# A change to a kernel

A Trainium2 kernel in raw Bass. Each change is traced through the code before it is run; then its result is given, and at the end why.

## The inputs

From the reference program:

~~~python
D_MODEL = 1024
BATCH = 1
SEQ = 512
DEPTH = 1
MEM_LEN = 256
N_ATT_HEADS = 8
ATT_HEAD_DIM = 64
ATT_WIDTH = N_ATT_HEADS * ATT_HEAD_DIM
N_RWKV_HEADS = 8
RWKV_HEAD_DIM = 64
RWKV_WIDTH = N_RWKV_HEADS * RWKV_HEAD_DIM
MIX_WIDTH = ATT_WIDTH + RWKV_WIDTH
MOBA_BLOCK = 256
MOBA_TOP_BLOCKS = 3
MOBA_Q_CHUNK = 16
DECAY_LORA = 64
ICLR_LORA = 64
VRES_LORA = 32
GATE_LORA = 128
RWKV_GN_EPS = 64e-5
N_MEM_HEADS = 4
MEM_HEAD_DIM = D_MODEL // N_MEM_HEADS
N_EXPERTS = 32
N_EXPERT_GROUPS = 8
EXPERTS_PER_GROUP = N_EXPERTS // N_EXPERT_GROUPS
TOP_K = 2
D_EXPERT = 512
MOE_ROW_BLOCK = 128
LN_EPS = 1e-5
RMS_EPS = 1e-6
NEG_INF = -1e30
DEEPNORM_ALPHA = (2 * DEPTH) ** 0.25
DEEPNORM_BETA = (8 * DEPTH) ** -0.25
SHIFT_COLS = 3 * RWKV_WIDTH + DECAY_LORA + ICLR_LORA + GATE_LORA
IN_COLS = 3 * ATT_WIDTH + SHIFT_COLS
RWKV_SPLITS = (RWKV_WIDTH, 2 * RWKV_WIDTH, 3 * RWKV_WIDTH, 3 * RWKV_WIDTH + DECAY_LORA, 3 * RWKV_WIDTH + DECAY_LORA + ICLR_LORA)
~~~

The reference program's inputs, by name, type and shape:

~~~text
x: float32 [1, 512, 1024]
mem: float32 [1, 256, 1024]
w_in: float32 [1, 1024, 3328]
w_in_vres: float32 [0, 1024, 32]
mu_shift: float32 [1, 1792]
mu_vres: float32 [0, 32]
w0: float32 [1, 512]
w_decay_up: float32 [1, 64, 512]
a0: float32 [1, 512]
w_iclr_up: float32 [1, 64, 512]
v0: float32 [0, 512]
w_vres_up: float32 [0, 32, 512]
w_gate_up: float32 [1, 128, 512]
k_k: float32 [1, 512]
k_a: float32 [1, 512]
r_k: float32 [1, 8, 64]
lnx_g: float32 [1, 512]
lnx_b: float32 [1, 512]
attn_out_g: float32 [1, 512]
w_out: float32 [1, 1024, 1024]
w_mem_q: float32 [1, 1024, 1024]
w_mem_kv: float32 [1, 1024, 2048]
w_mem_o: float32 [1, 1024, 1024]
w_router: float32 [1024, 32]
b_router: float32 [32]
w_exp_gate: float32 [1, 32, 1024, 512]
w_exp_up: float32 [1, 32, 1024, 512]
w_exp_down: float32 [1, 32, 512, 1024]
ln_g: float32 [1, 3, 1024]
ln_b: float32 [1, 3, 1024]
~~~

## The kernel

This version passes the check below. Parts that the changes do not touch are left out, as marked.

~~~python
from contextlib import ExitStack
import concourse.bass as bass
from concourse import mybir
ALU = mybir.AluOpType
ACT = mybir.ActivationFunctionType
F32 = mybir.dt.float32
I32 = mybir.dt.int32
U32 = mybir.dt.uint32
AX_X = mybir.AxisListType.X
P = 128
S = 512
D = 1024
KT = D // P
NT = S // P
# ... lines 15 to 24 left out
NE = 32
NGRP = 8
EPG = NE // NGRP
DE = 512
FT = DE // P
CAP = 64
WARM = 8
UNREAD = (26, 6, 8)
TOP_K = 2
# ... lines 34 to 49 left out
def hybrid_decoder_trunk(nc, x, x_t, mem_t, params, w_in, w_decay_up, w_iclr_up, w_gate_up, w_out, w_mem_q, w_mem_kv, w_mem_o, w_router,
                         b_router, w_exp_gate, w_exp_up, w_exp_down, ln_g, ln_b, out):
    ctx = ExitStack()
    with ctx:
        def sb(name, shape, dt=F32):
            return ctx.enter_context(nc.sbuf_tensor(name, shape, dt))
        def sem(name):
            return ctx.enter_context(nc.semaphore(name))
# ... lines 58 to 61 left out
        dve_step, act_step, pool_step = sem("dve_step"), sem("act_step"), sem("pool_step")
        steps = {"dve": 0, "act": 0, "pool": 0}
        def link(eng, ins):
            name, step = {id(nc.vector): ("dve", dve_step), id(nc.scalar): ("act", act_step),
                          id(nc.gpsimd): ("pool", pool_step)}[id(eng)]
            steps[name] += 1
            ins.then_inc(step, 1)
            eng.wait_ge(step, steps[name])
        tpair = ctx.enter_context(nc.psum_tensor("tpair", [P, 2, 512], F32))
        cpair = ctx.enter_context(nc.psum_tensor("cpair", [P, 2, 512], F32))
        bank = ([tpair[:, i, :] for i in range(2)] + [cpair[:, i, :] for i in range(2)]
                + [ctx.enter_context(nc.psum_tensor(f"bank{i}", [P, 512], F32)) for i in range(4, 8)])
        ident = sb("ident", [P, P])
        blkones = sb("blkones", [P, P])
# ... lines 76 to 101 left out
        half = [slice(0, 64), slice(64, 128)]
# ... lines 103 to 118 left out
        w_here = [sem(f"w_here{i}") for i in range(3)]
# ... lines 120 to 130 left out
        class Norm:
            def __init__(self, i):
                self.i = i
                self.here, self.added, self.var_done, self.rooted, self.centred, self.shifted = (
                    sem(f"ln{i}_{n}") for n in ("here", "added", "var_done", "rooted", "centred", "shifted"))
# ... lines 136 to 152 left out
            def root(self, act, t):
                act.wait_ge(self.var_done, t + 1)
                nc.scalar.activation(rstd[:, t:t + 1], rstd[:, t:t + 1], ACT.Sqrt).then_inc(self.rooted, 1)
# ... lines 156 to 162 left out
        x_back, wo_full, wo_read = sem("x_back"), sem("wo_full"), n1.added
        t1_full, t1_act, t1_dve = sem("t1_full"), sem("t1_act"), sem("t1_dve")
        x1T = arT
        A = ExitStack()
        with A:
# ... lines 168 to 181 left out
            with A1:
# ... lines 183 to 220 left out
                    return tile_of(vf, j) if kind == "V" else {"K": kf, "R": rf}[kind][:, j, :]
# ... lines 222 to 228 left out
                with nc.Block() as block:
# ... lines 230 to 326 left out
                    def _(act):
# ... lines 328 to 333 left out
                        for n, (kind, j) in enumerate(jobs):
# ... lines 335 to 369 left out
                            if kind == "nrm":
                                act.wait_ge(nrm_read, j + 1)
                                nc.scalar.activation(sq[:, j, :], sq[:, j, :], ACT.Sqrt).then_inc(rt_done, 1)
# ... lines 373 to 419 left out
                                nc.vector.scalar_tensor_tensor(d, chunked(z) if kind == "V" else z, cols[:, i:i + 1], d,
                                                               ALU.mult, ALU.add).then_inc(shifted, 1)
# ... lines 422 to 435 left out
            with A2:
# ... lines 437 to 552 left out
                with nc.Block() as block:
# ... lines 554 to 589 left out
                    def _(pe):
# ... lines 591 to 733 left out
                        def turned(m):
                            q, j = UNITS[m]
                            for hp in range(2):
                                job = ("turn", m, hp)
                                pe.wait_ge(p_norm, 2 * m + hp + 1)
                                quick_wait_room(pe, job)
                                for k in range(q + 1):
                                    last = nc.tensor.transpose(quick_bank(job)[:, k * P:(k + 1) * P],
                                                               pr[:, m % 2, hp, k * P:(k + 1) * P], ident[:, :])
                                last.then_inc(quick_done(job), 1)
# ... lines 744 to 811 left out
                        def tokens(t):
                            pe.wait_ge(n1.shifted, t + 1)
                            for hf in range(2):
                                job = ("x1T", t, hf)
                                quick_wait_room(pe, job)
                                for k in range(4):
                                    last = nc.tensor.transpose(quick_bank(job)[:, k * P:(k + 1) * P],
                                                               x1[:, t, 4 * hf + k:D:KT], ident[:, :])
                                last.then_inc(quick_done(job), 1)
# ... lines 821 to 873 left out
                    def _(act):
# ... lines 875 to 903 left out
                        def group_root(c):
                            act.wait_ge(gv_done, c + 1)
                            nc.scalar.activation(gv[:, c % 2, :], gv[:, c % 2, :], ACT.Sqrt).then_inc(gsq_done, 1)
# ... lines 907 to 917 left out
                        def turned(m):
                            q, j = UNITS[m]
                            for hp in range(2):
                                nk, job = (q + 1) * P, ("turn", m, hp)
                                quick_wait_full(act, job)
                                copy(prT[:, hp, 0:nk], quick_bank(job)[:, 0:nk]).then_inc(quick_free(job), 1)
# ... lines 924 to 932 left out
                        def heads_root(q):
                            act.wait_ge(ov_done, q + 1)
                            nc.scalar.activation(orm[:, :], orm[:, :], ACT.Sqrt).then_inc(osr_done, 1)
# ... lines 936 to 954 left out
                        def tokens(t):
                            for hf in range(2):
                                job = ("x1T", t, hf)
                                quick_wait_full(act, job)
                                copy(x1T[:, 4 * hf:4 * hf + 4, t * P:(t + 1) * P],
                                     quick_bank(job)[:, :].rearrange("p (k s) -> p k s", k=4)).then_inc(quick_free(job), 1)
# ... lines 961 to 1000 left out
                    def _(dve):
                        V = nc.vector
                        def masked(n):
                            dve.wait_ge(t_full, 7 * n + 1)
                            V.tensor_tensor(gg[:, n % 2, :, :, 1:5, :].rearrange("q h p k c -> q h p (k c)"),
                                            tpair[:, :, :].rearrange("q h (p c) -> q h p c", p=2),
                                            mask[:, :, :, :, :].rearrange("q p b a t -> q p (b a t)").unsqueeze(1)
                                            .to_broadcast([P, 2, 2, 4 * CH]), ALU.mult).then_inc(t_dve, 1)
                        def first_level(n):
                            dve.wait_ge(t_full, 7 * n + 2)
                            V.tensor_tensor(pcb[:, 0, :, :, :, :].rearrange("q g p s c -> q g (p s c)"),
                                            tpair[:, :, 0:384],
                                            base3[:, :, :, :].rearrange("q p s c -> q (p s c)").unsqueeze(1)
                                            .to_broadcast([P, 2, 384]), ALU.add).then_inc(t_dve, 1)
# ... lines 1015 to 1020 left out
                        def transition(n):
                            dve.wait_ge(a0_full, n + 1)
                            V.tensor_tensor(a0b[:, :, :, :].rearrange("q h p c -> q h (p c)"), tpair[:, :, 384:512],
                                            maskT[:, 0:2, :].rearrange("q a t -> q (a t)").unsqueeze(1)
                                            .to_broadcast([P, 2, 2 * CH]), ALU.mult).then_inc(a0_done, 1)
# ... lines 1026 to 1191 left out
        class Lists:
            KEPT = 905
            def __init__(self, flat):
                self.kept = flat[:, 0:self.KEPT]
                self.sel_rows = flat[:, 0:768].rearrange("p (k t f e) -> p k t f e", k=TOP_K, t=NT, f=3)
                self.caps, self.place, self.row_off = flat[:, 768:896], flat[:, 896:904], flat[:, 904:905]
                self.hit = flat[:, 1024:2048].rearrange("p (r c) -> p r c", c=2 * CAP)
                self.counts, self.thresholds = flat[:, 912:944], flat[:, 944:944 + S // CAP - 1]
                self.blk_f, self.most_f = flat[:, 952:952 + S // CAP - 1], flat[:, 960:961]
        more_i = sb("more_i", [P, 1], I32)
        lists_at = sb("lists", [P, SLOT // 2])
        ls = Lists(lists_at)
        stats = lists_at[:, 964:964 + 12 * NT].rearrange("p (t h i) -> p t h i", t=NT, h=2)
        kept_rows = nc.dram_tensor("kept_rows", (P, Lists.KEPT), F32, kind="Internal").ap()
        lists_out, lists_back, asked = sem("lists_out"), sem("lists_back"), sem("asked")
        tabs = sb("tabs", [P, NE, 4], I32)
        hits_done, tab_full, tabs_done = sem("hits_done"), sem("tab_full"), sem("tabs_done")
        place_down, tokens_known = sem("place_down"), sem("tokens_known")
        xg_here = [sem(f"xg_here{s}") for s in range(2)]
        xgt = sb("xgt", [P, 2, D])
        xg, xrow = xgt[:, 0, :], xgt[:, 1, :].rearrange("p (b c) -> p b c", b=2)
# ... lines 1213 to 1218 left out
        def token_columns(pe, ls, blk):
            for k in range(TOP_K):
                pe.wait_ge(hits_done, blk * TOP_K + (k + 1))
                for t in range(NT):
                    last = nc.tensor.matmul(bank[6][0:CAP, 0:NE], ls.hit[:, k * NT + t, 0:CAP], ls.sel_rows[:, k, t, 0, :],
                                            start=(k == 0 and t == 0), stop=(k == TOP_K - 1 and t == NT - 1))
            last.then_inc(tab_full, 1)
        def row_and_gate_columns(pe, ls):
            for k in range(TOP_K):
                for t in range(NT):
                    last = nc.tensor.matmul(bank[7][:, 0:2 * NE], ls.hit[:, k * NT + t, :],
# ... lines 1230 to 1239 stand in the diff
                                    ALU.mult)
            nc.vector.tensor_copy(tabs[:, :, 2].bitcast(F32), bank[7][:, NE:2 * NE]).then_inc(tabs_done, 1)
        HALF = SLOT // 2
        LAST = NE - 1
# ... lines 1244 to 1252 left out
        place_in = [sem(f"place_in{i}") for i in range(NPL)]
# ... lines 1254 to 1264 left out
        def piece(e, i, h):
            return places[number[e, i, h] % NPL]
# ... lines 1267 to 1272 left out
        with B:
# ... lines 1274 to 1276 left out
            qm_full, qm_read = sem("qm_full"), sem("qm_read")
# ... lines 1278 to 1284 left out
            ms_full, ms_max, mp_done, mp_norm = sem("ms_full"), sem("ms_max"), sem("mp_done"), sem("mp_norm")
            mpt_full, mpt_read, mo_full, mo_read = sem("mpt_full"), sem("mpt_read"), sem("mo_full"), sem("mo_read")
            mu_ = [(h, t) for h in range(MH) for t in range(NT)]
            turned = ((bank[2], bank[3]), (bank[4], bank[7]))
# ... lines 1289 to 1303 left out
            oh = sB("oh", [P, 3, NT, NE])
# ... lines 1305 to 1313 left out
            mo2_full = sem("mo2_full")
            route_consts = sem("route_consts")
            router_here, xs_out = sem("router_here"), sem("xs_out")
            t2_full, t2_act, t2_dve = sem("t2_full"), sem("t2_act"), sem("t2_dve")
            lg_full, lg_read, lt_full, aff_done = sem("lg_full"), sem("lg_read"), sem("lt_full"), sem("aff_done")
            oh_both, gates_done = sem("oh_both"), sem("gates_done")
            oh_done, rk_full, ids_done = sem("oh_done"), sem("rk_full"), sem("ids_done")
            flat = "p a b -> p (a b)"
        PE_LAST = (LAST - 1, LAST)
        extra = sb("extra", [P, HALF])
        places += [extra[:, :], lists_at[:, :]]
        halfp, gatec, eps, nmean = blkones[:, 0:2], blkones[:, 2:3], blkones[:, 3:4], blkones[:, 4:4 + NT]
        coefc = blkones[:, 10:11]
        tokc, rowc = blkones[:, 8:9].bitcast(I32), blkones[:, 9:10].bitcast(I32)
        total = blkones[:, 16:16 + 3 * NT].rearrange("p (t i) -> p t i", t=NT)
        xgT = sb("xgT", [P, KT, CAP])
        hs = sb("hs", [P, DE])
        hb, sil = hs[0:CAP, :], hs[CAP:P, :]
        hT = sb("hT", [P, 2, FT, CAP])
        ye = sb("ye", [P, 2, DE])
        comb = ye[:, :, :].rearrange("p a (t c) -> p a t c", t=NT)
# ... lines 1335 to 1341 stand in the diff
        sil_done, h_done = sem("sil_done"), sem("h_done")
        ht_full, ht_read, y_scaled = sem("ht_full"), sem("ht_read"), sem("y_scaled")
        comb_done, comb_full, comb_read = sem("comb_done"), sem("comb_full"), sem("comb_read")
        y_read, acc_full = [sem(f"y_read{i}") for i in range(NT)], sem("acc_full")
        mean_done, square_done, rows_sum = sem("mean_done"), sem("square_done"), sem("rows_sum")
        out_done = sem("out_done")
        f_end, f_cols, f_x, f_out = sem("f_end"), sem("f_cols"), sem("f_x"), sem("f_out")
        f_w = [sem(f"f_w{i}") for i in range(3)]
        f_t, f_xt, f_gu, f_sil, f_h = sem("f_t"), sem("f_xt"), sem("f_gu"), sem("f_sil"), sem("f_h")
        f_ht, f_hr, f_y, f_ys, f_xr = sem("f_ht"), sem("f_hr"), sem("f_y"), sem("f_ys"), sem("f_xr")
        both = (0, 1)
# ... lines 1353 to 1365 stand in the diff
        def down_read(eng, e):
            eng.wait_ge(w_read, read_at[e, DN, 1])
        def rows_out(eng):
            for s in range(2):
                eng.wait_ge(y_out[s], 16 * (LAST - 1) // 2)
        def further_blocks(eng, before, body):
            n = eng.value_load(more_i[0:1, 0:1], min_val=0, max_val=S // CAP - 1)
# ... lines 1373 to 1379 left out
        with nc.Block() as block:
            @block.sync
            def _(sp):
                def memory():
# ... lines 1384 to 1386 left out
                        load_piece(sp, n)
                    load_group(sp, GMO + 1, (qm_full, 4))
# ... lines 1389 to 1394 stand in the diff
                    sp.dma_start(wr[:, :, :], w_router.rearrange("(p k) n -> p k n", k=KT)).then_inc(router_here, 16)
                    sp.dma_start(brb[:, :], b_router.rearrange("(a n) -> a n", a=1).to_broadcast([P, NE]))\
# ... lines 1397 to 1422 left out
                def experts():
# ... lines 1424 to 1428 left out
                    sp.dma_start(kept_rows[:, :], ls.kept).then_inc(lists_out, 16)
# ... lines 1430 to 1434 left out
                    for n in range(NPL, len(stream)):
                        e, i, h = stream[n - NPL]
                        sp.wait_ge(w_read, read_at[e, DN if i == 2 else GU, h])
                        piece_here(sp, n - 4)
                        load_piece(sp, n)
                    def before():
                        down_read(sp, LAST - 2)
                        sp.dma_start(ls2.kept, kept_rows[:, :]).then_inc(lists_back, 16)
                    def body(blk):
                        with sp.Fori(0, NE) as e:
                            sp.wait_ge(f_end, turn_of(blk, e))
                            for i in range(3):
                                for h in range(2):
                                    sp.dma_start(further_piece(i, h), expert_w[i][e][:, h * HALF:(h + 1) * HALF])\
# ... lines 1449 to 1455 stand in the diff
                        if t == 2:
                            for h, src in enumerate((ln_g, ln_b)):
                                sp.dma_start(ln3[:, h, :], src[0, 2:3, :].to_broadcast([P, D])).then_inc(n3.here, 16)
                        sp.dma_start(yb[t], y_v[t * P:(t + 1) * P, :, :]).then_inc(y_read[t], 16)
                    for t in range(NT):
                        sp.wait_ge(n3.shifted, t + 1)
                        sp.dma_start(out[0, t * P:(t + 1) * P, :], ob[t]).then_inc(out_done, 16)
                    sp.wait_ge(out_done, 16 * NT)
                memory()
                routing()
                experts()
# ... lines 1467 to 1472 stand in the diff
                                         channel_multiplier=2, allow_small_or_imprecise_dtypes=True))
                    link(pool, pool.iota(ls.caps[:, :], pattern=[[0, 2], [1, CAP]], base=0, channel_multiplier=0,
                                         allow_small_or_imprecise_dtypes=True))
                    link(pool, pool.memset(ls.row_off[0:CAP, :], 2.0 * OFF))
                    link(pool, pool.memset(ls.row_off[CAP:P, :], 2.0 * OFF + 1.0))
                    link(pool, pool.tensor_tensor(ident4[:, :], ident[:, 0:NE], ident[:, NE:2 * NE], ALU.add))
                    link(pool, pool.tensor_tensor(ident4[:, :], ident4[:, :], ident[:, 2 * NE:3 * NE], ALU.add))
# ... lines 1480 to 1495 left out
                    pool.tensor_tensor(ls.sel_rows[:, :, :, 1, :], oh[:, 0:TOP_K, :, :],
                                       rowv[:, :, :].unsqueeze(3).to_broadcast(wide), ALU.mult).then_inc(ids_done, 1)
# ... lines 1498 to 1504 left out
                    pool.tensor_tensor(blkones[:, 15:16], blkones[:, 14:15], blkones[:, 14:15], ALU.add).then_inc(asked, 1)
                def experts():
# ... lines 1507 to 1509 left out
                    zero_i, one_f = halfp[:, 0:1].bitcast(I32), halfp[:, 1:2]
# ... lines 1511 to 1517 left out
                    def scatter(idx, src):
                        return pool.indirect_dma_start(y_rows[:, :], bass.IndirectOffsetOnAxis(idx.bitcast(U32), 0),
                                                       src, None, bounds_check=below(TOP_K * S * 2), oob_is_err=False)
                    def rows_in(e):
                        pool.wait_ge(xgt_full, e - 1)
                        pool.wait_ge(x_done, 2 * (e - 1))
                        gather(xg[half[e % 2], :], tabs[0:CAP, e, 0:1]).then_inc(xg_here[e % 2], 16)
                    gather(xg[half[1], :], tabs[0:CAP, 1, 0:1]).then_inc(xg_here[1], 16)
                    pool.wait_ge(tabs_done, 1)
# ... lines 1527 to 1532 stand in the diff
                        scatter(tabs[:, e, 1:2], ye[:, e % 2, :]).then_inc(y_out[e % 2], 16)
                    def before():
                        pool.wait_ge(xgt_full, LAST - 1)
                        pool.wait_ge(set_done, 2)
                        rows_out(pool)
                    def body(blk):
                        with pool.Fori(0, NE) as e:
# ... lines 1540 to 1550 stand in the diff
                            pool.wait_ge(f_ys, g)
                            scatter(rowc[:, :], ye[:, 0, :]).then_inc(f_out, 16)
# ... lines 1553 to 1561 stand in the diff
            def _(pe):
                def product(h):
                    pe.wait_ge(mpt_read, 2 * h + 2)
# ... lines 1565 to 1578 left out
                def memory():
                    def tokens(t):
                        pe.wait_ge(n1.shifted, t + 1)
                        for hf in range(2):
                            for k in range(4):
                                c = 4 * hf + k
                                last = nc.tensor.transpose(bank[2 * t + hf][:, k * P:(k + 1) * P],
                                                           x1[:, t, c:D:KT], ident[:, :])
                            last.then_inc(t1_full, 1)
# ... lines 1588 to 1643 left out
                def routing():
                    def tokens(t):
                        pe.wait_ge(n2.shifted, t + 1)
                        for hf in range(2):
                            for k in range(4):
                                c = 4 * hf + k
                                last = nc.tensor.transpose(bank[2 * t + hf][:, k * P:(k + 1) * P],
                                                           x1[:, t, c:D:KT], ident[:, :])
                            last.then_inc(t2_full, 1)
# ... lines 1653 to 1713 left out
                def experts():
# ... lines 1715 to 1718 left out
                    def turned_tokens(src, rows):
                        for k in range(KT):
                            last = turn(bank[0][:, k * CAP:(k + 1) * CAP], src[rows, k:D:KT], rows, k == 0)
                        return last
                    def turned_hidden():
# ... lines 1724 to 1734 stand in the diff
                    def down_terms(b, ht, w, h):
                        for j in range(FT // 2):
                            k = h * FT // 2 + j
                            for m in both:
                                o = j * D + m * 512
                                last = nc.tensor.matmul(bank[b][m * CAP:(m + 1) * CAP, :], ht[:, k, :],
                                                        w(2, h)[:, o:o + 512], start=(k == 0), stop=(k == FT - 1))
                        return last
                    def tokens(e):
                        pe.wait_ge(xg_here[e % 2], 16 * (e // 2 + 1))
                        turned_tokens(xg, half[e % 2]).then_inc(xgt_full, 1)
                    def gate_up(e, h):
# ... lines 1747 to 1753 stand in the diff
                    def down(e):
                        pe.wait_ge(ht_read, e + 1)
                        if e and e < LAST:
                            pe.wait_ge(y_scaled, e)
                        for h in range(2):
                            piece_here(pe, number[e, 2, h])
                            down_terms(5 if e < LAST else 0, hT[:, e % 2, :, :], lambda i, h: piece(e, i, h), h)\
                                .then_inc(w_read, 1)
                    def tables_turned():
                        pe.wait_ge(comb_done, 1)
                        for a in range(2):
                            for t in range(NT):
                                last = nc.tensor.transpose(bank[6 + a][:, t * P:(t + 1) * P], comb[:, a, t, :], ident[:, :])
                        last.then_inc(comb_full, 1)
                    tokens(0)
                    for e in range(LAST - 1):
                        gate_up(e, 0)
# ... lines 1771 to 1782 stand in the diff
                        with pe.Fori(0, NE) as e:
                            g = turn_of(blk, e)
                            pe.wait_ge(f_x, g * 16)
                            turned_tokens(xf, half[0]).then_inc(f_t, 1)
# ... lines 1787 to 1794 stand in the diff
                            pe.wait_ge(f_w[2], g * 32)
                            down_terms(5, hT[:, 0, :, :], further_piece, 0)
# ... lines 1797 to 1812 stand in the diff
                        else:
                            pe.wait_ge(rows_sum, t)
                        for hf in range(2):
                            for k in range(TOP_K if t == 2 else 1):
# ... lines 1817 to 1820 left out
                    def combined(t, a, alone):
                        for hf in range(2):
                            c = slice(hf * CAP, (hf + 1) * CAP)
                            last = nc.tensor.matmul(bank[acc[t][hf]][:, :], combT[c, a, t * P:(t + 1) * P],
                                                    ye[c, a, :], start=(a == 0), stop=(a == 1 and alone))
                        return last
                    pe.wait_ge(comb_read, 2)
# ... lines 1828 to 1833 stand in the diff
                    for t in (2, 3):
                        combined(t, 0, False)
# ... lines 1836 to 1842 left out
            def _(act):
                def memory():
                    def tokens(b):
                        t, hf = divmod(b, 2)
                        act.wait_ge(t1_full, b - 3)
                        nc.scalar.activation(x1T[:, 4 * hf:4 * hf + 4, t * P:(t + 1) * P],
                                             bank[b][:, :].rearrange("p (k s) -> p k s", k=4),
                                             ACT.Copy).then_inc(t1_act, 1)
# ... lines 1851 to 1859 left out
                    def query(n):
                        act.wait_ge(qm_full, n + 1)
                        nc.scalar.activation(qmT[:, q_order[n], :], bank[q_order[n]][:, :], ACT.Copy).then_inc(qm_read, 1)
                    for n in range(5):
                        query(n)
                    for n in range(len(mu_) + 3):
# ... lines 1866 to 1875 left out
                        if n >= NT + 2 and (n - NT - 2) % NT == 0:
                            h = (n - NT - 2) // NT
                            for m in range(MT):
# ... lines 1879 to 1881 left out
                                nc.scalar.activation(pmT[:, h % 2, m, :], turned[h % 2][m][:, :], ACT.Copy)\
# ... lines 1883 to 1885 left out
                    out(MH - 1)
                def routing():
# ... lines 1888 to 1893 stand in the diff
                    for t in range(NT - 1):
                        n2.root(act, t)
                        if t == 2:
                            tokens(0)
                            tokens(1)
# ... lines 1899 to 1904 left out
                    nc.scalar.activation(lg[:, 0:(NT - 1) * P], bank[0][:, 0:(NT - 1) * P], ACT.Copy).then_inc(lg_read, 1)
                    tokens(2 * (NT - 1))
                    act.wait_ge(lt_full, 1)
                    nc.scalar.activation(sa[:, 1, 0:NT - 1, :].rearrange("p t e -> p (t e)"),
                                         bank[1][:, 0:(NT - 1) * NE], ACT.Sigmoid).then_inc(aff_done, 1)
                    act.wait_ge(lt_full, 2)
                    nc.scalar.activation(sa[:, 1, NT - 1, :], bank[3][:, (NT - 1) * NE:P],
                                         ACT.Sigmoid).then_inc(aff_done, 1)
# ... lines 1913 to 1919 stand in the diff
                        nc.scalar.activation(sil, bank[1 + e % 3][0:CAP, :], ACT.Silu).then_inc(sil_done, 1)
                    def first_rows(e):
                        if e >= 2:
                            act.wait_ge(y_scaled, e - 1)
# ... lines 1924 to 1934 stand in the diff
                    for e in range(LAST - 1):
                        silu(e)
                        if e == 0:
# ... lines 1938 to 1974 stand in the diff
                                act.wait_ge(acc_full, 2 * t + hf - 1)
                                nc.scalar.activation(x3[t][:, hf * 512:(hf + 1) * 512], bank[acc[t][hf]][:, :], ACT.Copy,
                                                     accum_out=total[:, t, hf:hf + 1]).then_inc(copied, 1)
                        act.wait_ge(mean_done, t + 1)
                        nc.scalar.activation(spare[:, t % 2, :], x3[t], ACT.Square, bias=nmean[:, t:t + 1],
# ... lines 1980 to 1987 left out
            def _(dve):
# ... lines 1989 to 2009 left out
                def routing():
# ... lines 2011 to 2064 left out
                    for k, done in ((2, oh_done), (0, oh_both), (1, oh_both)):
                        V.tensor_tensor(oh[:, k, :, :].rearrange("p t (g i) -> p t g i", i=EPG),
                                        gsel.unsqueeze(3).to_broadcast(g4),
# ... lines 2068 to 2073 stand in the diff
                                              .to_broadcast(wide), ALU.mult))
                    link(dve, V.tensor_reduce(ls.place[:, :], ohr[:, :, :, :].rearrange("p k t e -> p (k t) e"), AX_X,
                                              ALU.add))
                    slots_of(dve, ls)
                    link(dve, V.tensor_tensor(w4[:, :, :, :].rearrange("p k t i -> p k (t i)"),
# ... lines 2079 to 2085 stand in the diff
                    link(dve, V.reciprocal(wsel[:, 2, :], wsel[:, 2, :]))
                    link(dve, V.tensor_tensor(wsel[:, 0:TOP_K, :], wsel[:, 0:TOP_K, :], wsel[:, 2, :].unsqueeze(1)
                                              .to_broadcast([P, TOP_K, NT]), ALU.mult))
                    V.tensor_tensor(ls.sel_rows[:, :, :, 2, :], oh[:, 0:TOP_K, :, :],
                                    wsel[:, 0:TOP_K, :].unsqueeze(3).to_broadcast(wide), ALU.mult).then_inc(gates_done, 1)
                    dve.wait_ge(rk_full, 2)
                    link(dve, V.tensor_reduce(ls.counts[:, :], bank[5][:, 0:P].rearrange("p (t e) -> p e t", t=NT), AX_X,
                                              ALU.add))
                    link(dve, V.tensor_reduce(ls.most_f[:, :], ls.counts[:, :], AX_X, ALU.max))
                    link(dve, V.tensor_scalar(ls.blk_f[:, :], ls.thresholds[:, :], ls.most_f[:, 0:1], None, ALU.is_lt))
# ... lines 2096 to 2112 stand in the diff
                    def hidden(e):
                        dve.wait_ge(sil_done, e + 1)
                        V.tensor_tensor(hb, bank[1 + e % 3][CAP:P, :], sil, ALU.mult).then_inc(h_done, 1)
                    def turned(e):
                        dve.wait_ge(ht_full, e + 1)
                        V.tensor_copy(hT[:, e % 2, :, :].rearrange("p k c -> p (k c)"), bank[4][:, 0:FT * CAP])\
                            .then_inc(ht_read, 1)
                    def out_rows(e):
                        dve.wait_ge(x_done, 2 * (e + 1))
                        if e >= 2:
                            dve.wait_ge(y_out[e % 2], 16 * (e // 2))
# ... lines 2124 to 2130 stand in the diff
                        turned(e)
                        out_rows(e)
                    def before():
                        dve.wait_ge(lists_back, 16)
                        rows_out(dve)
                        for e in PE_LAST:
                            dve.wait_ge(xg_here[e % 2], 16 * (e // 2 + 1))
                        dve.wait_ge(y_scaled, LAST - 1)
                    def body(blk):
                        dve.wait_ge(f_end, turn_of(blk, 0))
# ... lines 2141 to 2148 stand in the diff
                            V.tensor_tensor(hb, bank[1][CAP:P, :], sil, ALU.mult).then_inc(f_h, 1)
                            dve.wait_ge(f_ht, g)
                            V.tensor_copy(hT[:, 0, :, :].rearrange("p k c -> p (k c)"), bank[4][:, 0:FT * CAP])\
                                .then_inc(f_hr, 1)
# ... lines 2153 to 2164 stand in the diff
                    def summed(t):
                        if t < 2:
                            dve.wait_ge(rows_sum, t + 1)
# ... lines 2168 to 2223 left out
~~~

## The check

Each version is built for the chip and then run in the instruction-level simulator with its race detector on. The run must end, and the outputs must be finite and agree with the reference within bounds. A version can fail by a data race, a semaphore race, a deadlock, NaN or inf, wrong values, a read of memory that it has not written, or a refusal by the build. The simulator fills memory that was never written with NaN and refuses most reads of bytes that still belong to an earlier tile.

## Change 1, to the kernel above

~~~diff
--- before.py
+++ after.py
@@ -1230,10 +1230,10 @@
                                             ls.sel_rows[:, k, t, 1:3, :].rearrange("p f e -> p (f e)"),
                                             start=(k == 0 and t == 0), stop=(k == TOP_K - 1 and t == NT - 1))
             last.then_inc(tab_full, 1)
-        def tokens_read(dve, n):
+        def tokens_read(dve, tabs, n):
             dve.wait_ge(tab_full, 2 * n - 1)
             nc.vector.tensor_scalar(tabs[0:CAP, :, 0], bank[6][0:CAP, 0:NE], float(OFF), None, ALU.add).then_inc(tokens_known, 1)
-        def rows_and_gates_read(dve, ls, n):
+        def rows_and_gates_read(dve, tabs, ls, n):
             dve.wait_ge(tab_full, 2 * n)
             nc.vector.tensor_scalar(tabs[:, :, 1], bank[7][:, 0:NE], ls.row_off[:, 0:1], None, ALU.add)
             nc.vector.tensor_scalar(tabs[:, :, 3].bitcast(F32), bank[7][:, 0:NE], 2.0 * S - 2.0 * OFF, ALPHA, ALU.is_lt,
@@ -1335,7 +1335,9 @@
         combT = sb("combT", [P, 2, S])
         y_rows = nc.dram_tensor("y_rows", (TOP_K * S * 2, D // 2), F32, kind="Internal").ap()
         n3 = Norm(2)
-        set_done, late_out = sem("set_done"), sem("late_out")
+        set_done = sem("set_done")
+        zero_here, rows_cleared = sem("zero_here"), sem("rows_cleared")
+        last_oh = blkones[:, 32:32 + 2 * TOP_K * NT].rearrange("p (k t a) -> p k t a", k=TOP_K, t=NT)
         x_done, copied = sem("x_done"), sem("copied")
         y_out = [sem(f"y_out{s}") for s in range(2)]
         xgt_full, xgt_read, w_read = sem("xgt_full"), sem("xgt_read"), sem("w_read")
@@ -1353,13 +1355,16 @@
         y_v = y_rows.rearrange("(k t h) c -> t k (h c)", k=TOP_K, h=2)
         free = [places[n % NPL] for n in range(len(stream) - NPL, len(stream) - 12)]
         yb = [free[t].rearrange("p (k d) -> p k d", k=TOP_K) for t in range(NT)]
-        ob = [free[NT + t // 2][:, (t % 2) * D:(t % 2 + 1) * D] for t in range(NT)]
-        ln3 = free[6].rearrange("p (h d) -> p h d", h=2)
-        spare = free[7].rearrange("p (b d) -> p b d", b=2)
+        xgT_last = free[4][:, 0:KT * CAP].rearrange("p (k c) -> p k c", k=KT)
+        xgT2 = free[4][:, 512:512 + KT * CAP].rearrange("p (k c) -> p k c", k=KT)
+        xrow2, tabs2 = free[4][:, 1024:1536], free[4][:, 1536:1536 + 4 * NE].bitcast(I32).rearrange("p (e f) -> p e f", f=4)
+        ob = [free[5 + t // 2][:, (t % 2) * D:(t % 2 + 1) * D] for t in range(NT)]
+        ln3 = free[9].rearrange("p (h d) -> p h d", h=2)
+        spare = free[10].rearrange("p (b d) -> p b d", b=2)
         x3 = [yb[t][:, 0, :] for t in range(NT)]
-        further_piece = lambda i, h: free[2 * i + h]
-        xf = free[6][:, 0:D]
-        ls2 = Lists(free[8])
+        further_piece = lambda i, h: free[(0, 1, 2, 3, 5, 6)[2 * i + h]]
+        ls2 = Lists(free[7])
+        xf = free[8][:, 0:D]
         acc = ((6, 7), (3, 1), (2, 4), (5, 0))
         def gu_read(eng, e):
             eng.wait_ge(w_read, read_at[e, GU, 1])
@@ -1389,6 +1394,10 @@
                     sp.wait_ge(qm_full, 8)
                     load_piece(sp, 6)
                     load_piece(sp, 7)
+                    sp.wait_ge(zero_here, 1)
+                    sp.dma_start(y_rows.rearrange("(r p) c -> p r c", p=P),
+                                 xgt[:, 0, 0:512].unsqueeze(1).to_broadcast([P, 2 * TOP_K * S // P, D // 2]))\
+                        .then_inc(rows_cleared, 16)
                 def routing():
                     sp.wait_ge(n1.shifted, NT)
                     n2.load(sp)
@@ -1449,7 +1458,6 @@
                                         .then_inc(f_w[i], 16)
                     more = further_blocks(sp, before, body)
                     rows_out(sp)
-                    sp.wait_ge(late_out, 32)
                     down_read(sp, LAST - 2)
                     sp.wait_ge(f_end, more * NE + 1)
                     for t in range(NT):
@@ -1467,6 +1475,8 @@
             @block.gpsimd
             def _(pool):
                 def routing():
+                    pool.memset(xgt[:, 0, 0:512], 0.0).then_inc(zero_here, 1)
+                    pool.wait_ge(zero_here, 1)
                     link(pool, pool.iota(tokv[:, :], pattern=[[P, NT]], base=-OFF, channel_multiplier=1,
                                          allow_small_or_imprecise_dtypes=True))
                     link(pool, pool.iota(rowv[:, :, :], pattern=[[2 * S, TOP_K], [2 * P, NT]], base=-2 * OFF,
@@ -1527,6 +1537,7 @@
                     pool.memset(eps[:, :], LN_EPS).then_inc(set_done, 1)
                     pool.memset(halfp[:, 0:1], 0.0).then_inc(f_end, 1)
                     pool.memset(halfp[:, 1:2], 1.0).then_inc(set_done, 1)
+                    pool.wait_ge(rows_cleared, 16)
                     for e in range(LAST - 1):
                         rows_in(e + 2)
                         pool.wait_ge(y_scaled, e + 1)
@@ -1540,11 +1551,11 @@
                             g = turn_of(blk, e)
                             pool.wait_ge(f_end, g)
                             pool.wait_ge(tabs_done, blk + 1)
-                            pool.tensor_tensor(tokc[0:CAP, :], tabs[0:CAP, e, 0:1], zero_i[0:CAP, :], ALU.add).then_inc(f_cols, 1)
-                            pool.tensor_tensor(rowc[:, :], tabs[:, e, 1:2], zero_i, ALU.add).then_inc(f_cols, 1)
-                            pool.tensor_tensor(gatec[:, :], tabs[:, e, 2:3].bitcast(F32), one_f, ALU.mult)\
+                            pool.tensor_tensor(tokc[0:CAP, :], tabs2[0:CAP, e, 0:1], zero_i[0:CAP, :], ALU.add).then_inc(f_cols, 1)
+                            pool.tensor_tensor(rowc[:, :], tabs2[:, e, 1:2], zero_i, ALU.add).then_inc(f_cols, 1)
+                            pool.tensor_tensor(gatec[:, :], tabs2[:, e, 2:3].bitcast(F32), one_f, ALU.mult)\
                                 .then_inc(f_cols, 1)
-                            pool.tensor_tensor(coefc[:, :], tabs[:, e, 3:4].bitcast(F32), one_f, ALU.mult)\
+                            pool.tensor_tensor(coefc[:, :], tabs2[:, e, 3:4].bitcast(F32), one_f, ALU.mult)\
                                 .then_inc(f_cols, 1)
                             pool.wait_ge(f_cols, g * 4)
                             gather(xf[half[0], :], tokc[0:CAP, :]).then_inc(f_x, 16)
@@ -1553,9 +1564,6 @@
                             pool.wait_ge(f_out, g * 16)
                             pool.tensor_tensor(gatec[:, :], one_f, one_f, ALU.mult).then_inc(f_end, 1)
                     further_blocks(pool, before, body)
-                    for e in PE_LAST:
-                        pool.wait_ge(x_done, 2 * (e + 1))
-                        scatter(tabs[:, e, 1:2], xrow[:, e % 2, :]).then_inc(late_out, 16)
                 routing()
                 experts()
             @block.tensor
@@ -1724,11 +1732,11 @@
                         for k in range(FT):
                             last = turn(bank[4][:, k * CAP:(k + 1) * CAP], hb[:, k:DE:FT], half[0], k == 0)
                         return last
-                    def gate_up_terms(b, w, h):
+                    def gate_up_terms(b, xt, w, h):
                         for j in range(KT // 2):
                             k = h * KT // 2 + j
                             for m in both:
-                                last = nc.tensor.matmul(bank[b][m * CAP:(m + 1) * CAP, :], xgT[:, k, :],
+                                last = nc.tensor.matmul(bank[b][m * CAP:(m + 1) * CAP, :], xt[:, k, :],
                                                         w(m, h)[:, j * DE:(j + 1) * DE],
                                                         start=(k == 0), stop=(k == KT - 1))
                         return last
@@ -1747,7 +1755,7 @@
                         pe.wait_ge(xgt_read, e + 1)
                         for i in range(2):
                             piece_here(pe, number[e, i, h])
-                        gate_up_terms(1 + e % 3, lambda i, h: piece(e, i, h), h).then_inc(w_read, 1)
+                        gate_up_terms(1 + e % 3, xgT if e < LAST else xgT_last, lambda i, h: piece(e, i, h), h).then_inc(w_read, 1)
                     def hidden(e):
                         pe.wait_ge(h_done, e + 1)
                         turned_hidden().then_inc(ht_full, 1)
@@ -1771,12 +1779,14 @@
                         gate_up(e, 1)
                         if e == 0:
                             tables_turned()
-                        if e + 1 < LAST - 1:
-                            tokens(e + 1)
+                        tokens(e + 1)
                         hidden(e)
                         down(e)
+                    pe.wait_ge(xgt_read, LAST)
+                    tokens(LAST)
                     def before():
                         pe.wait_ge(y_scaled, LAST - 1)
+                        pe.wait_ge(xgt_read, NE)
                     def body(blk):
                         token_columns(pe, ls2, blk)
                         row_and_gate_columns(pe, ls2)
@@ -1787,8 +1797,8 @@
                             pe.wait_ge(f_xt, g)
                             pe.wait_ge(f_w[0], g * 32)
                             pe.wait_ge(f_w[1], g * 32)
-                            gate_up_terms(1, further_piece, 0)
-                            gate_up_terms(1, further_piece, 1).then_inc(f_gu, 1)
+                            gate_up_terms(1, xgT2, further_piece, 0)
+                            gate_up_terms(1, xgT2, further_piece, 1).then_inc(f_gu, 1)
                             pe.wait_ge(f_h, g)
                             turned_hidden().then_inc(f_ht, 1)
                             pe.wait_ge(f_hr, g)
@@ -1797,16 +1807,13 @@
                             down_terms(5, hT[:, 0, :, :], further_piece, 1).then_inc(f_y, 1)
                     further_blocks(pe, before, body)
                     e, f = PE_LAST
-                    tokens(e)
                     gate_up(e, 0)
                     gate_up(e, 1)
-                    tokens(f)
                     gate_up(f, 0)
                     hidden(e)
                     gate_up(f, 1)
                     down(e)
                     hidden(f)
-                    down(f)
                     def rows(t):
                         if t == 2:
                             pe.wait_ge(y_read[t], 16)
@@ -1828,6 +1835,7 @@
                     pe.wait_ge(y_scaled, LAST)
                     combined(0, 0, True)
                     combined(1, 0, True)
+                    down(f)
                     pe.wait_ge(y_scaled, NE)
                     combined(0, 1, True).then_inc(acc_full, 1)
                     combined(1, 1, True).then_inc(acc_full, 1)
@@ -1888,6 +1896,8 @@
                     def tokens(b):
                         t, hf = divmod(b, 2)
                         act.wait_ge(t2_full, b + 1)
+                        if b == 1:
+                            act.wait_ge(rows_cleared, 16)
                         nc.scalar.activation(x2T[hf][:, :, t * P:(t + 1) * P],
                                              bank[b][:, :].rearrange("p (k s) -> p k s", k=4),
                                              ACT.Copy).then_inc(t2_act, 1)
@@ -1913,7 +1923,10 @@
                 def experts():
                     def tokens(e):
                         act.wait_ge(xgt_full, e + 1)
-                        nc.scalar.activation(xgT[:, :, :].rearrange("p k c -> p (k c)"), bank[0][:, :], ACT.Copy)\
+                        if e == LAST:
+                            down_read(act, LAST - 3)
+                        to = xgT if e < LAST else xgT_last
+                        nc.scalar.activation(to[:, :, :].rearrange("p k c -> p (k c)"), bank[0][:, :], ACT.Copy)\
                             .then_inc(xgt_read, 1)
                     def silu(e):
                         gu_read(act, e)
@@ -1924,11 +1937,6 @@
                         for h in range(2):
                             nc.scalar.activation(xrow[half[h], e % 2, :], xg[half[e % 2], h * 512:(h + 1) * 512], ACT.Copy,
                                                  scale=tabs[half[e % 2], e, 3:4].bitcast(F32)).then_inc(x_done, 1)
-                    def unscaled(e):
-                        act.wait_ge(y_out[e % 2], 16 * (LAST - 1) // 2)
-                        down_read(act, e)
-                        nc.scalar.activation(ye[:, e % 2, :], bank[5 if e < LAST else 0][:, :], ACT.Copy)\
-                            .then_inc(y_scaled, 1)
                     act.wait_ge(tabs_done, 1)
                     tokens(0)
                     first_rows(0)
@@ -1938,37 +1946,31 @@
                             act.wait_ge(comb_full, 1)
                             for a in range(2):
                                 nc.scalar.activation(combT[:, a, :], bank[6 + a][:, :], ACT.Copy).then_inc(comb_read, 1)
-                        if e + 1 < LAST - 1:
-                            tokens(e + 1)
-                            first_rows(e + 1)
+                        tokens(e + 1)
+                        first_rows(e + 1)
+                    tokens(LAST)
+                    first_rows(LAST)
                     def before():
                         act.wait_ge(y_scaled, LAST - 1)
                     def body(blk):
                         with act.Fori(0, NE) as e:
                             g = turn_of(blk, e)
                             act.wait_ge(f_t, g)
-                            nc.scalar.activation(xgT[:, :, :].rearrange("p k c -> p (k c)"), bank[0][:, :], ACT.Copy)\
+                            nc.scalar.activation(xgT2[:, :, :].rearrange("p k c -> p (k c)"), bank[0][:, :], ACT.Copy)\
                                 .then_inc(f_xt, 1)
                             act.wait_ge(f_cols, g * 4)
                             for h in range(2):
-                                nc.scalar.activation(xrow[half[h], 0, :], xf[half[0], h * 512:(h + 1) * 512], ACT.Copy,
+                                nc.scalar.activation(xrow2[half[h], :], xf[half[0], h * 512:(h + 1) * 512], ACT.Copy,
                                                      scale=coefc[half[0], :]).then_inc(f_xr, 1)
                             act.wait_ge(f_gu, g)
                             nc.scalar.activation(sil, bank[1][0:CAP, :], ACT.Silu).then_inc(f_sil, 1)
                     more = further_blocks(act, before, body)
                     act.wait_ge(f_end, more * NE + 1)
                     e, f = PE_LAST
-                    tokens(e)
-                    first_rows(e)
-                    gu_read(act, e)
-                    tokens(f)
-                    first_rows(f)
                     silu(e)
                     silu(f)
                     act.wait_ge(set_done, 1)
-                    nc.scalar.activation(nmean[:, 0:1], eps[:, :], ACT.Sqrt)
-                    unscaled(e)
-                    unscaled(f)
+                    nc.scalar.activation(blkones[:, 62:63], eps[:, :], ACT.Sqrt)
                     for t in range(NT):
                         if t >= 2:
                             for hf in range(2):
@@ -2068,6 +2070,7 @@
                                         oh4[:, k, :, :].unsqueeze(2).to_broadcast(g4), ALU.mult).then_inc(done, 1)
                     wide = [P, TOP_K, NT, NE]
                     dve.wait_ge(oh_both, 2)
+                    link(dve, V.tensor_copy(last_oh[:, :, :, :], oh[:, 0:TOP_K, :, LAST - 1:NE]))
                     dve.wait_ge(rk_full, 1)
                     link(dve, V.tensor_tensor(ohr[:, :, :, :], oh[:, 0:TOP_K, :, :],
                                               bank[4][:, 0:P].rearrange("p (t e) -> p t e", t=NT).unsqueeze(1)
@@ -2079,7 +2082,7 @@
                                               oh4[:, 0:TOP_K, :, :].rearrange("p k t i -> p k (t i)"),
                                               sa4[:, 1, :, :].rearrange("p t i -> p (t i)").unsqueeze(1)
                                               .to_broadcast([P, TOP_K, NT * EPG]), ALU.mult))
-                    tokens_read(dve, 1)
+                    tokens_read(dve, tabs, 1)
                     link(dve, V.tensor_reduce(wsel[:, 0:TOP_K, :].rearrange("p k t -> p (k t)"),
                                               w4[:, :, :, :].rearrange("p k t i -> p (k t) i"), AX_X, ALU.add))
                     link(dve, V.tensor_tensor(wsel[:, 2, :], wsel[:, 0, :], wsel[:, 1, :], ALU.add))
@@ -2096,17 +2099,16 @@
                     link(dve, V.tensor_reduce(ls.most_f[:, :], ls.blk_f[:, :], AX_X, ALU.add))
                     link(dve, V.tensor_copy(more_i[:, :], ls.most_f[:, :]))
                     def combination(a):
-                        e = PE_LAST[a]
                         for t in range(NT):
-                            link(dve, V.tensor_scalar(comb[:, a, t, :], ls.hit[:, t, :], ls.sel_rows[:, 0, t, 2, e:e + 1], None,
+                            link(dve, V.tensor_scalar(comb[:, a, t, :], ls.hit[:, t, :], last_oh[:, 0, t, a:a + 1], None,
                                                       ALU.mult))
                             last = V.scalar_tensor_tensor(comb[:, a, t, :], ls.hit[:, NT + t, :],
-                                                          ls.sel_rows[:, 1, t, 2, e:e + 1], comb[:, a, t, :], ALU.mult, ALU.add)
+                                                          last_oh[:, 1, t, a:a + 1], comb[:, a, t, :], ALU.mult, ALU.add)
                         return last
                     dve.wait_ge(ids_done, 2)
                     dve.wait_ge(gates_done, 1)
                     combination(0)
-                    rows_and_gates_read(dve, ls, 1)
+                    rows_and_gates_read(dve, tabs, ls, 1)
                     combination(1).then_inc(comb_done, 1)
                 def experts():
                     V = nc.vector
@@ -2124,7 +2126,7 @@
                         if e == 0:
                             dve.wait_ge(comb_full, 1)
                         down_read(dve, e)
-                        V.scalar_tensor_tensor(ye[:, e % 2, :], bank[5][:, :], tabs[:, e, 2:3].bitcast(F32), xrow[:, e % 2, :],
+                        V.scalar_tensor_tensor(ye[:, e % 2, :], bank[5 if e < LAST else 0][:, :], tabs[:, e, 2:3].bitcast(F32), xrow[:, e % 2, :],
                                                ALU.mult, ALU.add).then_inc(y_scaled, 1)
                     for e in range(LAST - 1):
                         hidden(e)
@@ -2141,8 +2143,8 @@
                         V.tensor_scalar(ls2.place[:, :], ls2.place[:, :], -float(CAP), None, ALU.add).then_inc(place_down, 1)
                         dve.wait_ge(place_down, blk)
                         slots_of(dve, ls2)
-                        tokens_read(dve, blk + 1)
-                        rows_and_gates_read(dve, ls2, blk + 1)
+                        tokens_read(dve, tabs2, blk + 1)
+                        rows_and_gates_read(dve, tabs2, ls2, blk + 1)
                         with dve.Fori(0, NE) as e:
                             g = turn_of(blk, e)
                             dve.wait_ge(f_sil, g)
@@ -2153,12 +2155,16 @@
                             dve.wait_ge(f_xr, g * 2)
                             dve.wait_ge(f_cols, g * 4)
                             dve.wait_ge(f_y, g)
-                            V.scalar_tensor_tensor(ye[:, 0, :], bank[5][:, :], gatec[:, :], xrow[:, 0, :], ALU.mult, ALU.add)\
+                            V.scalar_tensor_tensor(ye[:, 0, :], bank[5][:, :], gatec[:, :], xrow2, ALU.mult, ALU.add)\
                                 .then_inc(f_ys, 1)
                     further_blocks(dve, before, body)
-                    for e in PE_LAST:
-                        hidden(e)
-                        turned(e)
+                    e, f = PE_LAST
+                    hidden(e)
+                    turned(e)
+                    hidden(f)
+                    out_rows(e)
+                    turned(f)
+                    out_rows(f)
                     def rows(t):
                         dve.wait_ge(y_read[t], 16)
                         V.tensor_tensor(x3[t], yb[t][:, 0, :], yb[t][:, 1, :], ALU.add).then_inc(rows_sum, 1)
~~~

### Trace

1. Hunks in order.
- tokens_read and rows_and_gates_read take `tabs` as a parameter.
- `late_out` goes; `zero_here`, `rows_cleared` and `last_oh` (blkones columns 32:48) are new.
- The `free` places are reassigned: xgT_last, xgT2, xrow2 and tabs2 in free[4], ob in 5 and 6, ls2 in 7, xf in 8, ln3 in 9, spare in 10.
- SP zeroes `y_rows` from xgt; pool memsets that source; pool waits `rows_cleared` before its loop.
- Pool's body reads tabs2; its late scatters go.
- PE: tokens(30) and tokens(31) move before the further blocks; down(31) moves behind combined(0,0) and combined(1,0).
- ACT: a `rows_cleared` wait at b == 1; `unscaled` goes; the early Sqrt writes column 62.
- DVE: comb takes one-hots; out_rows runs for 30 and 31.

2. Shapes. `y_rows` is (2048, 512), so "(r p) c" with p=128 gives r=16, and `2 * TOP_K * S // P` is 16. `last_oh` is 2·2·4 = 16 columns, 32:48, the same shape as `oh[:, 0:TOP_K, :, LAST - 1:NE]`, [128,2,4,2]. The visible blkones columns are 0:11, 14:16 and 16:28, so 32:48 and 62 are clear of them. In free[4]: 0:512, 512:1024, 1024:1536 and 1536:1664 are disjoint inside HALF, which holds at least the 2048 columns of `Lists`.

3. Does free[10] exist? NPL's definition is left out. free has NPL-12 entries, so index 10 needs NPL at least 23. With 23 and six pieces per expert in expert order, free[4] is piece 196-23 = 173, the last of expert 28, which is exactly what `down_read(act, LAST - 3)` covers, and free[5..10] are 174..179, expert 29. The numbers fit that value; the printed lines do not prove it.

4. Clearing. Pool: `pool.memset(xgt[:, 0, 0:512], 0.0).then_inc(zero_here, 1)`; SP waits zero_here 1, then issues the DMA with +16. Could a later write of xgt overtake its source read? ACT waits `rows_cleared` 16 at b == 1, before the first x2T[1] write; where x2T lies is left out. The wait fits x2T[1] lying on xgt. Pool waits `rows_cleared` before any scatter. SP's later y reads follow `rows_out`, whose increments come from scatters behind that wait. Both semaphores have one increment each. Pool's memset is its first instruction in this block, so SP cannot wait for ever.

5. Gather schedule. rows_in(e+2) for e=0 gives expert 2; for e=29 it gives 31. rows_in(31) waits xgt_full 30 and x_done 60, so expert 29 has left the odd half. PE tokens(30) waits xg_here[0] at 256, sixteen even gathers; tokens(31) waits xg_here[1] at 256, sixteen odd ones, the first being the gather before the loop. Is there a cycle at trip 29? rows_in(30) is issued at pool trip 28, behind y_scaled 28 of trip 27; PE at trip 29 has already finished down(28). It needs x_done 58, set by ACT at trip 27. None waits on tokens(30), so this runs.

6. Bank 0 and xgT. tokens(e+1) overwrites bank 0 only after gate_up(e,0) has waited xgt_read e+1; for tokens(31) the explicit `pe.wait_ge(xgt_read, LAST)` does it. ACT's copy of tokens(30) into xgT follows xgt_full 31, which PE raises after gate_up(29,1); the Trainium skill's TensorE page says matmuls complete in program order. tokens(31) goes to xgT_last because gate_up(30) still needs xgT. Further blocks reuse bank 0 after `pe.wait_ge(xgt_read, NE)`.

7. xrow. first_rows(e) waits y_scaled e-1, i.e. out_rows(e-2) done. For 30 that is 29, for 31 it is 30. DVE produces both without needing anything from these rows. out_rows(30) and out_rows(31) wait x_done 62 and 64: satisfied.

8. Tail order. PE: gate_up(30,0), (30,1), (31,0), hidden(30), gate_up(31,1), down(30), hidden(31), combined, down(31). The w_read order is unchanged: down(30) still follows gate_up(31,1). DVE: hidden(30), turned(30), hidden(31), out_rows(30), turned(31), out_rows(31).
Can silu(31) overwrite `sil` while hidden(30) reads it? silu waits only gu_read, but gate_up(31,1) sits behind PE hidden(30), which waited h_done 31. hb is rewritten after turned(30) waited ht_full 31, so the transposes have read it. out_rows(30) needs down(30), which needs ht_read 31 and y_scaled 30: met. PE then needs y_scaled 31 for combined(0,0), down(31) needs ht_read 32 from turned(31), and y_scaled 32 follows. No cycle.

9. Accumulation banks. combined(0) uses 6 and 7, combined(1) 3 and 1. Bank 1 held expert 30's gate/up, read before h_done 31; bank 3 held expert 29's. down(31) writes bank 0, whose transposed tokens were read by xgt_read 32. combined(3) takes banks 5 and 0 only after y_scaled 32. Bank 2 is free by h_done 32, bank 4 by ht_read 32.

10. Removed waits. SP loses `late_out`; no scatter stands behind it any more. `unscaled` waited y_out 240 before writing ye; out_rows waits `16 * (e // 2)` = 240 for both experts. If further blocks ran, ye[:, 0] is still read by their scatter: hidden(30) needs sil_done 31, and ACT waited f_end past f_out first. ACT's `gu_read(act, e)` guarded xgT, which tokens(31) no longer writes.

11. Values. Formerly comb carried the gate, and coef·x was scattered. Now ye = bank·gate + xrow, comb is a 0/1 table, and the rows of `y_rows` that the last two experts no longer scatter hold zero. Each term appears once. An empty slot has gate 0, coefficient 0 and finite stale rows; its comb entry is 0.

12. tabs2. Entries 30 and 31 of tabs are needed after the further blocks, and the body writes and reads only tabs2: `tokens_read(dve, tabs2, blk + 1)`, and the final copy also names the parameter. Pool waits tabs_done blk+1 before reading; DVE waits f_end before rewriting. DVE's out_rows(29) passed its down_read(29), so free[4] is idle. further_piece skips index 4, so xgT_last survives until gate_up(31). ls2 (7) and xf (8) meet no further piece.

13. Weighing. No fault follows from the printed lines. The riskiest new access is ACT's write of xgT_last into a weight place, closed by `down_read(act, LAST - 3)` given the count in step 3; next comes the zero source shared with xgt, closed by the `rows_cleared` wait at b == 1. NPL, x2T's location and the semaphore total remain unseen. The forecast is a pass.

Verdict before the run: it passes the check (chance of passing: 80 in 100).

### Result

The version passed the check. It also gave the right result on a Trainium2 chip.

## Why change 1 passed

A near version failed with a data race:

~~~text
RaceCondition: Single-core race (core 0)
WRITE(blkones) without proper synchronization with prior op WRITE(blkones) which is Activation instruction #456, but this WRITE is only synchronized with Activation instructions through #455.
Prior Instruction I-7795 : ACT Activation wait:S[set_done]>=1 out=[dt.float32@blkones_set+4:[[128, 128], [1, 1]]] in=[dt.float32@blkones_set+3:[[128, 128], [1, 1]], 0, 1, 0] func=ActivationFunctionType.Sqrt 
[cut]
~~~

From that version to this one:

~~~diff
--- before.py
+++ after.py
@@ -1971,5 +1971,5 @@
                     silu(f)
                     act.wait_ge(set_done, 1)
-                    nc.scalar.activation(nmean[:, 0:1], eps[:, :], ACT.Sqrt)
+                    nc.scalar.activation(blkones[:, 62:63], eps[:, :], ACT.Sqrt)
                     for t in range(NT):
                         if t >= 2:
~~~

The easiest place to break was the early `ACT.Sqrt` on ScalarE, which reads `eps` and whose result only needs somewhere to land. In the kernel before the change it wrote `nmean[:, 0:1]`, and `unscaled(e)` and `unscaled(f)` followed it on ACT, each raising `y_scaled`. PE's wait for `y_scaled` at NE therefore also ordered the Sqrt, likely on to the later writer of `nmean`.

The change removes `unscaled` and lets DVE's `out_rows` raise `y_scaled`, so no ACT increment follows the Sqrt before the sums for t = 0. The near version kept `nmean[:, 0:1]`. Its message gives `blkones_set+4`, which is column 4, the first of `nmean` at 4:8. The new write was ordered with ACT only through #455, likely `silu(f)`, the activation printed just before Sqrt #456. The second writer is cut; likely it is DVE writing `nmean` in `summed(t)`, of which only the wait on `rows_sum` for t < 2, a semaphore that DVE itself raises, is printed.

`nc.scalar.activation(blkones[:, 62:63], eps[:, :], ACT.Sqrt)` moves the result to a column that no printed line uses, and the wait on `set_done` covers `eps`. The rule, from the message, is that two writes of the same bytes need an ordering. It passed in the simulator and gave the right result on the chip.

The trace in hindsight. The forecast was right. Steps 2, 10 and 13 carried it, but the real risk was only half closed: step 2 found column 62 clear, while step 10 listed the waits that left with `unscaled` and missed that its `y_scaled` increments had ordered the Sqrt. Step 13 ranked xgT_last and the zero source instead.



Recounted: 16·30//2 = 240 and 16·15 = 240; gathers for tokens(30) and tokens(31) need 16·16 = 256; 192 + 4 − 23 = 173. The run settles that index 10 exists, hence NPL at least 23; exactly 23 stays unproved. Step 3's count and step 4's place of x2T rested on left-out lines.

To carry over. When a change removes an engine's last increments before a tail section, check which earlier writes of that engine those increments also ordered, even a throw-away result parked in a buffer that is written again later.
